# A change to a kernel

A Trainium2 kernel in Tile. Each change is traced through the code before it is run; then its result is given, and at the end why.

## The inputs

From the reference program:

~~~python
D_MODEL = 1024
BATCH = 1
SEQ = 512
DEPTH = 2
HEAD_DIM = 64
ROPE_THETA = 10000.0
NORM_EPS = 1e-6
QUERY_BLOCK = 128
N_MEM = 256
SWA_HEADS = 8
SWA_KV_HEADS = 2
SWA_WINDOW = 128
NSA_HEADS = 8
NSA_KV_GROUPS = 2
NSA_CMP_BLOCK = 32
NSA_CMP_STRIDE = 16
NSA_SEL_BLOCK = 64
NSA_N_SEL = 16
NSA_WINDOW = 512
NSA_FORCE_BONUS = 1e4
MLA_HEADS = 8
MLA_Q_RANK = 384
MLA_KV_RANK = 256
MLA_NOPE_DIM = 64
MLA_ROPE_DIM = 32
MLA_V_DIM = 64
XATTN_HEADS = 4
XATTN_HEAD_DIM = 128
D_FF = -(-8 * D_MODEL // (3 * 256)) * 256
N_BRANCH = 3
IN_SPLITS = (
    SWA_HEADS * HEAD_DIM, SWA_KV_HEADS * HEAD_DIM, SWA_KV_HEADS * HEAD_DIM,
    NSA_HEADS * HEAD_DIM,
    NSA_KV_GROUPS * HEAD_DIM, NSA_KV_GROUPS * HEAD_DIM,
    NSA_KV_GROUPS * HEAD_DIM, NSA_KV_GROUPS * HEAD_DIM,
    NSA_KV_GROUPS * HEAD_DIM, NSA_KV_GROUPS * HEAD_DIM,
    NSA_HEADS * 3,
    MLA_Q_RANK, MLA_KV_RANK, MLA_ROPE_DIM,
    N_BRANCH * D_MODEL,
)
D_IN = sum(IN_SPLITS)
~~~

The reference program's inputs, by name, type and shape:

~~~text
x: float32 [1, 512, 1024]
mem: float32 [1, 256, 1024]
positions: int32 [1, 512]
norm_mix: float32 [2, 1024]
w_in: float32 [2, 1024, 5816]
swa_sinks: float32 [2, 8]
nsa_pe_k: float32 [2, 32, 64]
nsa_pe_v: float32 [2, 32, 64]
nsa_wk1: float32 [2, 2048, 64]
nsa_wk2: float32 [2, 64, 64]
nsa_wv1: float32 [2, 2048, 64]
nsa_wv2: float32 [2, 64, 64]
mla_q_norm: float32 [2, 384]
mla_w_q_b: float32 [2, 384, 768]
mla_kv_norm: float32 [2, 256]
mla_w_kv_b: float32 [2, 256, 1024]
w_br_a: float32 [2, 512, 1024]
w_br_b: float32 [2, 512, 1024]
w_br_c: float32 [2, 512, 1024]
w_out: float32 [2, 1024, 1024]
norm_xattn: float32 [2, 1024]
norm_mem: float32 [2, 1024]
w_xq: float32 [2, 1024, 512]
w_xkv: float32 [2, 1024, 1024]
w_xo: float32 [2, 512, 1024]
norm_ffn: float32 [2, 1024]
w_gate_up: float32 [2, 1024, 5632]
w_down: float32 [2, 2816, 1024]
norm_final: float32 [1024]
~~~

## The kernel

This version passes the check below. Parts that the changes do not touch are left out, as marked.

~~~python
from contextlib import ExitStack
import numpy as np
import concourse.bass as bass
import concourse.tile as tile
from concourse import mybir
F32 = mybir.dt.float32
F32R = mybir.dt.float32r
I32 = mybir.dt.int32
AF = mybir.ActivationFunctionType
OP = mybir.AluOpType
AX = mybir.AxisListType
PSUM = bass.MemoryType.PSUM
DRAM = bass.MemoryType.DRAM
S, D, DEPTH, NMEM = 512, 1024, 2, 256
KT = D // 128
# ... lines 16 to 22 left out
TWO_PI = 2 * np.pi
# ... lines 24 to 26 left out
T_KS, T_KW, T_VS, T_VW, T_BQ = 9, 10, 11, 12, 13
T_GA, T_CQA, T_CKV, T_GB, T_GC = 17, 25, 28, 30, 38
N_WIN = 46
G_MIX, G_X, G_MEM, G_FFN, G_Q, G_KV, G_LAYER = 0, 8, 16, 24, 32, 35, 37
G_FINAL = DEPTH * G_LAYER
def limbs():
    out, rest = [], TWO_PI
# ... lines 34 to 41 left out
STAGE = None
FLUSH = "flush"
# ... lines 44 to 49 left out
def skew(tasks):
    active = []
    for task in tasks:
        if task is FLUSH:
            while active:
                active = yield from advance(active)
            continue
        more = yield from stage(task)
        active = yield from advance(active)
        if more:
            active.append(task)
    while active:
        active = yield from advance(active)
# ... lines 63 to 87 left out
def drain(stream):
    for _ in stream:
        pass
# ... lines 91 to 103 left out
class Trunk:
    def __init__(self, ctx, tc, a, plan):
        self.plan, self.order, self.used, self.loaded, self.halved = plan, [], 0, 0, 0
        self.raw, self.ready, self.kept = {}, {}, ()
        self.tc, self.nc, self.a = tc, tc.nc, a
        self.vcols, self.pact, self.lags = 6, 0, (1, 3)
        self.ratio = (3.0, 2.0, 2.0, 2.0)
        self.sh = ctx.enter_context(tc.tile_pool(name="shared", bufs=1))
        self.ps = ctx.enter_context(tc.tile_pool(name="psum", bufs=2, space=PSUM))
        self.dr = ctx.enter_context(tc.tile_pool(name="dram", bufs=1, space=DRAM))
    def tmp(self, shape=(128, 512), dt=F32):
        return self.sh.tile(list(shape), dt, name="tmp", tag="tmp", bufs=5)
    def mm(self, n=512):
        return self.ps.tile([128, 512], F32, name="mm", tag="mm", bufs=3)[:, :n]
    def tt(self, out, a, b, op, eng=None):
        (eng or self.nc.vector).tensor_tensor(out=out, in0=a, in1=b, op=op)
    def split(self, hi, lo, src, scale=None, eng=None):
        nc = self.nc
        if scale is None:
            nc.scalar.copy(hi, src)
            (eng or nc.vector).tensor_tensor(out=lo, in0=src, in1=hi.bitcast(F32), op=OP.subtract)
        else:
            nc.scalar.activation(hi, src, AF.Copy, scale=scale)
            nc.vector.scalar_tensor_tensor(lo, src, scale, hi.bitcast(F32), op0=OP.mult, op1=OP.subtract)
    def unit(self, *src, nblk=8):
        i = self.used
        self.used += 1
        if self.plan is None:
            self.order.append((src, nblk))
            return NULL, NULL
        assert self.plan[i] == (src, nblk)
        self.load(i + 1)
        self.halve(i)
        return self.ready.pop(i)
# ... lines 138 to 142 left out
    def ahead(self):
# ... lines 144 to 146 left out
    def load(self, last, cuts=1):
        while self.loaded <= min(last, len(self.plan) - 1):
            src, nblk = self.plan[self.loaded]
            raw = self.sh.tile([128, 1024], F32, name="wraw", tag="wraw", bufs=2)
            n = nblk * 128 // cuts
            for j in range(cuts):
                self.nc.sync.dma_start(raw[:, j * n:j * n + n], self.a[src[0]][src[1:]][:, j * n:j * n + n])
            self.raw[self.loaded] = raw
            self.loaded += 1
    def halve(self, last, cuts=1):
        nc = self.nc
        while self.halved <= min(last, len(self.plan) - 1):
            i = self.halved
            raw, n = self.raw.pop(i), self.plan[i][1] * 128
            if self.plan[i][0] in self.kept:
                wh, wl = (self.ff.tile([128, n], F32R, name=f"k{t}", tag=f"k{t}", bufs=KT) for t in "hl")
            else:
                wh = self.sh.tile([128, 1024], F32R, name="wh", tag="wh", bufs=2)
                wl = self.sh.tile([128, 1024], F32R, name="wl", tag="wl", bufs=2)
            n //= cuts
            c = self.vcols * n // 8
# ... lines 168 to 175 stand in the diff
        nc = self.nc
        wh, wl = w
        for i, b in enumerate(blocks):
            c = slice(b * 128, b * 128 + 128)
            xh, xl = x[i]
            nc.tensor.matmul(ps, wh[:, c], xh, start=i == 0, stop=False)
            nc.tensor.matmul(ps, wh[:, c], xl, start=False, stop=False)
            nc.tensor.matmul(ps, wl[:, c], xh, start=False, stop=i == len(blocks) - 1)
            if i == ahead:
                self.ahead()
            yield 650
    def proj(self, src, x, n=512):
        w = self.unit(*src, nblk=len(x))
        ps = self.mm(n)
        yield from self.mm3(ps, w, range(len(x)), x, ahead=1)
        return ps
    def norm_begin(self, n=512, eng=None, pool=None):
        return {"n": n, "acc": None, "x": [], "eng": eng or self.nc.gpsimd, "pool": pool or self.sh}
    def norm_tile(self, st, xt, eng=None, end=False):
        nc, n = self.nc, st["n"]
        if st["acc"] is None:
            sq = st["acc"] = st["pool"].tile([128, n], F32, name="acc", tag="acc", bufs=2 if n == 256 and st["pool"] is not self.sh else 1)
            new = True
        else:
            sq = self.tmp()[:, :n]
            new = False
        if eng is None:
            nc.scalar.activation(sq, xt, AF.Square)
        else:
            self.tt(sq, xt, xt, OP.mult, eng)
        if end:
            st["end"] = sq
        elif not new:
            self.tt(st["acc"], st["acc"], sq, OP.add, st["eng"])
    def norm_split(self, st, xk, k, g0):
        h = self.sh.tile([128, 512], F32R, name=f"xh{k}", tag=f"xh{k}", bufs=1)
        lo = self.sh.tile([128, 512], F32R, name=f"xl{k}", tag=f"xl{k}", bufs=1)
        self.split(h, lo, xk, self.gains[:, g0 + k:g0 + k + 1])
        st["x"].append((h, lo))
    def norm_end(self, st, dim, out, pool=None):
# ... lines 216 to 222 stand in the diff
            if "end" in st:
                nc.tensor.matmul(ps[:, j:j + 1], st["end"][:, c], self.ones[:, 0:1], start=False, stop=True)
        yield 250
        sd = self.sh.tile([128, 4], F32, name="st", tag="st", bufs=8)[:, :nb]
        nc.scalar.activation(sd, ps, AF.Sqrt, scale=1.0 / dim, bias=self.eps)
        nc.vector.reciprocal(sd, sd)
        shape = [128, nb, 128]
# ... lines 230 to 236 stand in the diff
        nc.scalar.copy(r, ps)
        out["r"] = r
    def av_tile(self, n=256):
        return self.ps.tile([128, 512], F32, name="av", tag="av", bufs=1)[:, :n]
    def rows(self, src, n):
        if self.plan is None:
            return NULL
        return bass.AP(tensor=src.tensor, offset=src.offset, ap=[[0, 128], [1, n]])
    def consts(self):
        nc, sh = self.nc, self.sh
        self.gains = sh.tile([128, G_FINAL + 8], F32, name="gains")
        nc.sync.dma_start(self.gains, self.a["gains"])
        self.eps = sh.tile([128, 1], F32, name="eps")
        nc.vector.memset(self.eps, EPS)
        self.sqrt = sh.tile([128, 1], F32, name="sqrt")
        self.ones = sh.tile([128, 128], F32, name="ones")
        nc.vector.memset(self.ones, 1.0)
        self.ident = sh.tile([128, 128], F32, name="ident")
        nc.gpsimd.affine_select(out=self.ident, in_=self.ones, pattern=[[1, 128]], base=0, channel_multiplier=-1,
                                compare_op=OP.is_equal, fill=0.0)
        self.causal = sh.tile([128, 512], F32, name="causal")
# ... lines 258 to 260 left out
        self.window = sh.tile([128, 256], F32, name="window")
# ... lines 262 to 265 left out
                                channel_multiplier=1, compare_op=OP.is_ge, fill=-BIG)
        self.cmask = sh.tile([128, NQ, 32], F32, name="cmask")
        nc.vector.memset(self.cmask, 0.0)
        nc.gpsimd.affine_select(out=self.cmask, in_=self.cmask, pattern=[[128, NQ], [-16, 32]], base=-31,
# ... lines 270 to 276 stand in the diff
        self.posf = sh.tile([128, 512], F32, name="rstd", tag="rstd", bufs=2)
        nc.vector.tensor_copy(self.posf, pi)
        sk = sh.tile([128, DEPTH * 8], F32, name="sinks")
        nc.sync.dma_start(sk, self.rows(self.a["sinks"], DEPTH * 8))
        self.sinks = sk
        self.nsink = sh.tile([128, DEPTH * 8], F32, name="nsink")
# ... lines 283 to 289 stand in the diff
        for c in limbs():
# ... lines 291 to 304 stand in the diff
        return out
    def swap(self, f):
        s = self.tmp()
        for q in (0, 64):
# ... lines 309 to 311 left out
    def rotate(self, f, s):
        t = self.tmp()
        self.tt(s, s, self.sin, OP.mult, self.nc.gpsimd)
        self.tt(t, f, self.cos, OP.mult)
        self.tt(t, t, s, OP.add)
        return t
    def q_tiles(self, qr):
        q = self.at.tile([128, 2, 512], F32R, name="q", tag="q", bufs=2)
        nc = self.nc
        nc.scalar.copy(q[0:64, 0], qr[0:64])
        nc.scalar.copy(q[64:128, 1], qr[64:128])
        self.tt(q[64:128, 0], qr[0:64], q[0:64, 0].bitcast(F32), OP.subtract)
        self.tt(q[0:64, 1], qr[64:128], q[64:128, 1].bitcast(F32), OP.subtract)
        return q
    def k_tiles(self, kr):
        k = self.at.tile([128, 3, 512], F32R, name="k", tag="k", bufs=2)
        nc = self.nc
        nc.scalar.copy(k[0:64, 0], kr[0:64])
        nc.scalar.copy(k[64:128, 1], kr[64:128])
        self.tt(k[0:64, 2], kr[0:64], k[0:64, 0].bitcast(F32), OP.subtract)
        self.tt(k[64:128, 2], kr[64:128], k[64:128, 1].bitcast(F32), OP.subtract)
        nc.scalar.copy(k[64:128, 0], kr[0:64])
        nc.scalar.copy(k[0:64, 1], kr[64:128])
        return k
    def v_split(self, tp):
        nc = self.nc
        v = self.at.tile([128, 2, 4, 128], F32R, name="v", tag="v", bufs=2)
        src = tp.rearrange("p b (g d) -> p g b d", g=2)
        for g in range(2):
            h = v[:, g, :, 64 * g:64 * g + 64]
            nc.scalar.copy(h, src[:, g])
            self.tt(v[:, g, :, 64 - 64 * g:128 - 64 * g], src[:, g], h.bitcast(F32), OP.subtract)
# ... lines 344 to 346 left out
        for j in range(n):
            self.nc.tensor.transpose(tp[:, j], src[:, j * 128:j * 128 + 128], self.ident)
        return tp[:, :n]
# ... lines 350 to 356 stand in the diff
        s = self.swap(f)
        yield STAGE
        yield 0
        yield STAGE
        box["q", t] = self.q_tiles(self.rotate(f, s))
    def k_task(self, src, x, n, box, key):
        ps = yield from self.proj(src, x)
# ... lines 364 to 369 left out
        box[key] = self.k_tiles(self.rotate(f, s))
    def v_task(self, src, x, n, box, key):
        ps = yield from self.proj(src, x)
# ... lines 373 to 378 left out
        box[key] = self.v_split(tp)
    class Half:
        def __init__(self, o, scores, blocks, mask, scale, value, after, av=None, pre=None, last=True, init=3e38,
                     sink=None, gate=None):
# ... lines 383 to 391 left out
        def peak(self, i):
            o, n = self.o, 128 * len(self.blocks[i])
            p = self.p[i] = o.pp.tile([128, 512], F32, name="p", tag="p", bufs=o.pbufs)[:, :n]
            st = self.st[i] = o.sh.tile([128, 4], F32, name="st", tag="st", bufs=8)
            o.nc.vector.tensor_tensor_reduce(out=p, in0=self.ps.pop(i), in1=self.mask(self.blocks[i]),
                                             scale=-self.scale, scalar=self.init, op0=OP.add, op1=OP.min,
# ... lines 398 to 432 left out
                self.av["ps"] = self.o.av_tile()
# ... lines 434 to 453 left out
    def attend(self, jobs):
        q, done, out = [], [], []
        ls, lt = self.lags
        def step(new):
# ... lines 458 to 473 left out
            if done and not (len(q) > lt and q[-lt] is not None and q[-lt][0] is done[0]):
                h = done.pop(0)
                cost += h.values()
                if h.last:
                    out.append(lambda: h.after(h.av["ps"]))
            q.append(new)
# ... lines 480 to 489 left out
    def out_half(self, of, av, g, half):
        m = slice(64 * g, 64 * g + 64)
        x = slice(64 - 64 * g, 128 - 64 * g)
        c = slice(256 * half, 256 * half + 256)
        t = self.tmp()
# ... lines 495 to 501 stand in the diff
            q, k = box["q", t], box["k"]
            def f(ps, i, bl):
                qs = slice((2 * half + i) * 128, (2 * half + i) * 128 + 128)
                ks = slice(bl[0] * 128, bl[0] * 128 + 128 * len(bl))
                m = slice(64 * g, 64 * g + 64)
                nc.tensor.matmul(ps, q[:, g, qs], k[:, g, ks], start=True, stop=False)
                nc.tensor.matmul(ps, q[m, g, qs], k[m, 2, ks], start=False, stop=True)
                return 220
            return f
        for t in range(4):
            yield lambda t=t: ("q", t) in box
            of.append(self.of_tile())
            for g in range(2):
                h = l * 8 + t + 4 * g
                for half in range(2):
                    blocks = [[b for b in (i - 1, i) if b >= 0] for i in (2 * half, 2 * half + 1)]
                    yield self.Half(self, scores(t, g, half), blocks, lambda bl: self.window[:, 256 - 128 * len(bl):],
                                    SC64, lambda u, b, g=g: [(box["v"][:, g, b], u.ph), (box["v"][:, g, b], u.pl)],
                                    lambda ps, o=of[t], g=g, half=half: self.out_half(o, ps, g, half),
                                    init=self.nsink[:, h:h + 1], sink=self.sinks[:, h:h + 1])
    def compress_task(self, l, x, n, i, b):
        nc, at = self.nc, self.at
        ps = yield from self.proj(("w_in", l, (T_KC, T_VC)[i]), x)
# ... lines 525 to 547 left out
        ps = self.av_tile()[0:64, 0:64]
# ... lines 549 to 558 left out
        if i == 0:
# ... lines 560 to 565 left out
            nc.scalar.copy(kb[0:64, 0:32], ps[0:64, 0:32])
            nc.scalar.copy(kb[64:128, 32:64], ps[64:128, 32:64])
            b["kb"] = kb
        else:
            ps = self.av_tile()[0:64, 0:64]
# ... lines 571 to 573 left out
            vb = at.tile([64, 2, 128], F32R, name="vb", tag="vb", bufs=1)
            nc.vector.tensor_copy(vb, self.causal[0:64, 0:256].rearrange("p (g d) -> p g d", g=2))
            for g in range(2):
                rows = slice(32 * g, 32 * g + 32)
                h = vb[rows, g, 64 * g:64 * g + 64]
                nc.scalar.copy(h, ps[rows])
                self.tt(vb[rows, g, 64 - 64 * g:128 - 64 * g], ps[rows], h.bitcast(F32), OP.subtract)
            b["vb"] = vb
    def misc_task(self, l, x, n, b):
        nc, at = self.nc, self.at
        ps = yield from self.proj(("w_in", l, T_MISC), x)
        yield STAGE
        misc = self.evac(ps, n["r"])
        yield STAGE
# ... lines 588 to 603 stand in the diff
        qf = b["f", t]
        ps = self.ps.tile([128, 4, 64], F32, name="s", tag="s", bufs=2)
        for i in range(NQ):
            nc.tensor.matmul(ps[:, i], qf[:, i * 128:i * 128 + 128], b["kb"], start=True, stop=True)
        yield 1700
        c = at.tile([128, NQ, 2, 32], F32, name="c", tag="c", bufs=1)
        for g in range(2):
            self.tt(c[:, :, g], ps[:, :, 32 * g:32 * g + 32], self.cmask, OP.add)
        st = at.tile([128, NQ, 2], F32, name="cst", tag="cst", bufs=2)
        sm = at.tile([128, NQ, 2], F32, name="cst", tag="cst", bufs=2)
        nc.vector.tensor_reduce(st, c, axis=AX.X, op=OP.max)
        nc.vector.tensor_scalar(st, st, GUARD, None, op0=OP.max)
        bc = [128, NQ * 2, 32]
        cf = c.rearrange("p q g c -> p (q g) c")
        self.tt(cf, cf, st.rearrange("p q g -> p (q g)")[:, :, None].to_broadcast(bc), OP.subtract)
        nc.scalar.activation(c, c, AF.Exp, scale=SC64)
        yield STAGE
        nc.vector.tensor_reduce(sm, c, axis=AX.X, op=OP.add)
        nc.vector.tensor_scalar(sm, sm, 1e-30, None, op0=OP.max)
        nc.vector.reciprocal(sm, sm)
        for g in range(2):
            h = 3 * (t + 4 * g)
            self.tt(sm[:, :, g:g + 1], sm[:, :, g:g + 1], b["gate"][:, :, h:h + 1], OP.mult)
        self.tt(cf, cf, sm.rearrange("p q g -> p (q g)")[:, :, None].to_broadcast(bc), OP.mult)
        yield STAGE
        tp = self.ps.tile([128, 4, 128], F32, name="tp", tag="tp", bufs=2)
        for i in range(NQ):
            nc.tensor.transpose(tp[0:64, i], c[:, i].rearrange("p g c -> p (g c)"), self.ident)
        yield 430
        pc = at.tile([64, 2, 512], F32R, name="pc", tag="m4", bufs=3)
        self.split(pc[:, 0], pc[:, 1], tp[0:64].rearrange("p a b -> p (a b)"))
        b["pc", t] = pc
    def jobs_b(self, b, of):
        nc = self.nc
        def scores(t, key, g, half):
            q, k = b["q", t], b[key]
            def f(ps, i, bl):
                qs = slice((2 * half + i) * 128, (2 * half + i) * 128 + 128)
                ks = slice(0, 128 * len(bl))
# ... lines 643 to 653 left out
        for t in range(4):
            yield lambda t=t: ("pc", t) in b and ("q", t) in b
            of.append(self.of_tile())
            for g in range(2):
                h = t + 4 * g
                for half in range(2):
                    av = {}
                    blocks = [list(range(i + 1)) for i in (2 * half, 2 * half + 1)]
                    for br, k, v in ((1, "ks", "vs"), (2, "kw", "vw")):
                        gate = [b["gate"][:, 2 * half + i, h * 3 + br:h * 3 + br + 1] for i in range(2)]
                        yield self.Half(self, scores(t, k, g, half), blocks,
                                        lambda bl: self.causal[:, 512 - 128 * len(bl):], SC64,
                                        lambda u, bb, g=g, v=v: [(b[v][:, g, bb], u.ph), (b[v][:, g, bb], u.pl)],
                                        lambda ps, o=of[t], g=g, half=half: self.out_half(o, ps, g, half), av=av,
                                        pre=(lambda ps, t=t, g=g, half=half: add_cmp(ps, t, g, half)) if br == 1 else None,
                                        last=br == 2, gate=gate)
# ... lines 670 to 682 stand in the diff
            o = self.at.tile([128, 2, 512], F32R, name="lat", tag="lat", bufs=5)
# ... lines 684 to 725 stand in the diff
            q, k, _ = box[h]
            def f(ps, i, bl):
                qs = slice((2 * half + i) * 128, (2 * half + i) * 128 + 128)
                ks = slice(0, 128 * len(bl))
                nc.tensor.matmul(ps, q[0:96, 0, qs], k[0:96, 0, ks], start=True, stop=False)
                nc.tensor.matmul(ps, q[0:96, 0, qs], k[0:96, 1, ks], start=False, stop=False)
                nc.tensor.matmul(ps, q[0:96, 1, qs], k[0:96, 0, ks], start=False, stop=True)
                return 165 * len(bl)
            return f
        for h in range(8):
            yield lambda h=h: h in box
            if h % 2 == 0:
                of.append(self.of_tile())
            v = box[h][2]
            for half in range(2):
                blocks = [list(range(i + 1)) for i in (2 * half, 2 * half + 1)]
                yield self.Half(self, scores(h, half), blocks, lambda bl: self.causal[:, 512 - 128 * len(bl):], SC96,
                                lambda u, b, v=v: [(v[:, b], u.ph), (v[:, b], u.pl)],
                                lambda ps, o=of[h // 2], g=h % 2, half=half: self.out_half(o, ps, g, half))
    def merge_tasks(self, l, x, n, br, of, done=None):
# ... lines 746 to 761 left out
        def product(i):
            if i % 2 == 0:
                ws[i // 2] = self.unit("w_br", l, br, i // 2)
            w = ws[i // 2]
            b0 = 4 * (i % 2)
            ps = self.mm()
            yield from self.mm3(ps, w, range(b0, b0 + 4), os, ahead=1 if i % 2 else None)
            yield STAGE
            t = ts.pop(i)
            if br == 0:
                m = self.mx.tile([128, 512], F32, name="mg", tag="mg", bufs=8)
                self.mg.append(m)
                nc.vector.scalar_tensor_tensor(m, t, 1.0, ps, op0=OP.add, op1=OP.mult)
            else:
                m = self.mg[i]
                nc.vector.scalar_tensor_tensor(t, t, 1.0, ps, op0=OP.add, op1=OP.mult)
                self.tt(m, m, t, OP.add, nc.gpsimd)
            if done is not None:
                yield STAGE
                done(m)
        out = [halves()]
        for i in range(0, 8, 2):
            out += [gate(i), gate(i + 1), product(i), product(i + 1)]
        return out
    def layer(self, l, st, n, xsrc, last):
        nc, tc = self.nc, self.tc
        x = st["x"]
        with ExitStack() as xstack:
            with tc.tile_pool(name=f"mix{l}", bufs=1, reuse_waits="tile") as self.mx:
                self.mg = []
# ... lines 792 to 805 stand in the diff
                    t = xp.tile([128, 512], F32, name=f"x{k}")
                    nc.sync.dma_start(t, xsrc[:, k])
                    xt.append(t)
# ... lines 809 to 814 stand in the diff
                        o = wo.tile([128, 2, 512], F32R, name="mo", tag="mo", bufs=8)
                        self.split(o[:, 0], o[:, 1], m, self.half)
                        ms.append((o[:, 0], o[:, 1]))
                    st = self.norm_begin()
                    def out_task(i):
                        ps = yield from self.proj(("w_out", l, i), ms)
                        yield STAGE
                        self.tt(xt[i], xt[i], ps, OP.add)
                        self.norm_split(st, xt[i], i, l * G_LAYER + G_X)
                        self.norm_tile(st, xt[i])
                    mt = self.merge_tasks(l, x, n, 2, oc, done)
                    drain(skew(mt[:3] + mem["prep"][0:4] + mt[3:9] + mem["prep"][4:8] + mt[9:] + mem["prep"][8:]
                               + [mem["kv"](0), mem["kv"](1), FLUSH] + [out_task(i) for i in range(KT)]
                               + [mem["kv"](2), mem["kv"](3), FLUSH]))
            with tc.tile_pool(name=f"xa{l}", bufs=1, reuse_waits="tile") as xa:
                st, n = self.cross(l, st, xt, xa, mem)
# ... lines 831 to 838 stand in the diff
        fill = skew([self.misc_task(l, x, n, b), self.q_task(w(T_AQ + 2), x, n, a, 2),
                     self.compress_task(l, x, n, 1, b), self.q_task(w(T_AQ + 3), x, n, a, 3),
# ... lines 841 to 867 stand in the diff
        nc = self.nc
        st, n, mt = self.norm_begin(NMEM), {}, []
        out = {"k": {}, "v": {}}
        def prep(k):
# ... lines 872 to 877 left out
            self.split(o[:, 0], o[:, 1], f, self.gains[:, c:c + 1])
            self.norm_tile(st, f)
            mt.append((o[:, 0], o[:, 1]))
        def kv(i):
            ps = yield from self.proj(("w_xkv", l, i), mt, NMEM)
            yield STAGE
            f = self.tmp()[:, :NMEM]
            self.tt(f, ps, n["r"], OP.mult)
            if i < 4:
                o = pool.tile([128, 2, NMEM], F32R, name="xk", tag="xk", bufs=4)
                self.split(o[:, 0], o[:, 1], f)
                out["k"][i] = o
            else:
                yield STAGE
                tp = self.tp4(f, 2)
                yield 220
                yield STAGE
                o = self.at.tile([128, 2, 2, 128], F32R, name="xv", tag="xv", bufs=4)
                self.split(o[:, 0], o[:, 1], tp)
                out["v"][i - 4] = o
# ... lines 898 to 900 left out
    def cross(self, l, st, xt, xa, mem):
        nc = self.nc
        self.at = xa
        x, n, qs, os = st["x"], {}, {}, {}
        self.pp, self.pn, self.pb, self.pbufs = xa, 2, 4, 5
        def q_task(i):
            ps = yield from self.proj(("w_xq", l, i), x)
            yield STAGE
            f = self.evac(ps, n["r"])
            o = xa.tile([128, 2, 512], F32R, name="xq", tag="xq", bufs=4)
            self.split(o[:, 0], o[:, 1], f)
            qs[i] = o
# ... lines 913 to 937 left out
        drain(skew([self.norm_end(st, D, n), q_task(0), q_task(1), mem["kv"](4)]))
# ... lines 939 to 941 left out
        st, n = self.norm_begin(), {}
# ... lines 943 to 953 left out
        drain(skew([out_task(i) for i in range(KT)]))
        return st, n
    def ffn(self, l, st, n, xt, ff, last):
        nc = self.nc
        x = st["x"]
        st2, n2 = self.norm_begin(), {}
# ... lines 960 to 983 left out
        tasks, f0 = [self.norm_end(st, D, n)], 0
        for part, kn in enumerate(FFN_PARTS):
            new = [t for j in range(f0, f0 + kn) for t in (gate(j), up(j, part))]
            if part:
                tasks += new[:1] + [down(i, part - 1) for i in range(KT)] + new[1:]
            else:
                tasks += new
            f0 += kn
        if not last:
            drain(skew(tasks + [FLUSH] + [down(i, len(FFN_PARTS) - 1) for i in range(KT)]))
            return st2, n2
        self.ff, self.kept = ff, [("w_d2", l, i) for i in range(KT)]
        ws, sh, rh = {}, [self.norm_begin(256, nc.vector, ff) for _ in range(2)], [{}, {}]
        def down_half(i, half):
            c = slice(256 * half, 256 * half + 256)
            if half == 0:
                ws[i] = self.unit("w_d2", l, i, nblk=FFN_PARTS[-1])
            ps = self.mm(256)
            yield from self.mm3(ps, ws[i], range(FFN_PARTS[-1]), [(h[:, c], o[:, c]) for h, o in hs[-1]],
                                ahead=1 if half == 0 else None)
            yield STAGE
            self.tt(xt[i][:, c], xt[i][:, c], ps, OP.add)
            if i == 0 and half == 0:
                nc.scalar.activation(self.sqrt, self.eps, AF.Sqrt)
            self.norm_tile(sh[half], xt[i][:, c], end=i == KT - 1)
# ... lines 1009 to 1015 stand in the diff
                nc.sync.dma_start(self.a["out"][:, i, c], t)
        tasks += [FLUSH] + [down_half(i, 0) for i in range(KT)]
        tasks += [down_half(0, 1), self.norm_end(sh[0], D, rh[0]), down_half(1, 1), down_half(2, 1), down_half(3, 1),
                  final(0)] + [down_half(i, 1) for i in range(4, KT)]
        drain(skew(tasks + [FLUSH, self.norm_end(sh[1], D, rh[1]), FLUSH, final(1)]))
# ... lines 1021 to 1026 left out
def build(ctx, tc, a, plan, depth):
    nc = tc.nc
    o = Trunk(ctx, tc, a, plan)
    o.half = o.sh.tile([128, 1], F32, name="half")
    st, n = o.norm_begin(eng=nc.vector), {}
    with tc.tile_pool(name="first", bufs=1, side="right", reuse_waits="tile") as fp:
        xs = []
        for k in range(KT):
            t = fp.tile([128, 512], F32, name=f"f{k}")
            nc.sync.dma_start(t, a["x"][:, k])
            xs.append(t)
# ... lines 1038 to 1052 left out
        st, n = o.layer(l, st, n, a["x"] if l == 0 else o.spill, l == depth - 1)
    return o
def _units(w, per):
    K, N = w.shape
    t = w.reshape(K // 128, 128, N // 128, 128).transpose(2, 1, 0, 3)
    t = t.reshape(N // 128 // per, per, 128, K // 128, 128).transpose(0, 2, 1, 3, 4)
    return t.reshape(N // 128 // per, 128, per * K)
def _columns():
    off = np.cumsum([0, 512, 128, 128, 512, 128, 128, 128, 128, 128, 128, 24, 384, 256, 32, 3072])
    aq, ak, av, bq, kc, vc, ks, vs, kw, vw, bg, cqa, ckv, ckr, gbr = off[:-1]
# ... lines 1063 to 1071 left out
    return np.concatenate(out)
def _pack(i):
    f = np.float32
    L = DEPTH
# ... lines 1076 to 1080 left out
    w_in = np.concatenate([i["w_in"], np.zeros((L, D, 1), f)], axis=2)
    a["w_in"] = np.stack([_units(w_in[l][:, cols], 1) for l in range(L)])
    pairs = np.concatenate([np.r_[64 * t:64 * t + 64, 64 * (t + 4):64 * (t + 4) + 64] for t in range(4)])
    a["w_br"] = np.stack([np.stack([_units(i["w_br_a"][l][pairs], 2), _units(i["w_br_b"][l][pairs], 2),
                                    _units(i["w_br_c"][l], 2)]) for l in range(L)])
    a["w_out"] = np.stack([_units(i["w_out"][l], 1) for l in range(L)])
    a["w_xq"] = np.stack([_units(i["w_xq"][l], 1) for l in range(L)])
    a["w_xkv"] = np.stack([_units(i["w_xkv"][l], 1) for l in range(L)])
    a["w_xo"] = np.stack([_units(i["w_xo"][l], 2) for l in range(L)])
    nf = sum(FFN_PARTS)
    gu = np.concatenate([np.r_[128 * j:128 * j + 128, (nf + j) * 128:(nf + j) * 128 + 128] for j in range(nf)])
    a["w_gu"] = np.stack([_units(i["w_gate_up"][l][:, gu], 1) for l in range(L)])
    full = 128 * 8
    a["w_d"] = np.stack([np.concatenate([_units(i["w_down"][l][p * full:(p + 1) * full], 1) for p in range(2)])
# ... lines 1095 to 1107 stand in the diff
    a["sinks"] = i["swa_sinks"].reshape(-1)
    g = []
    for l in range(L):
        for n in ("norm_mix", "norm_xattn", "norm_mem", "norm_ffn", "mla_q_norm", "mla_kv_norm"):
            g.append(i[n][l].reshape(-1, 128).T)
# ... lines 1113 to 1121 stand in the diff
    import concourse.tile as _tile
    from concourse.bass_utils import run_bass_kernel_spmd as _run
    nc = _bacc.Bacc("TRN2", target_bir_lowering=False, num_devices=1)
    arrays = _pack({k: np.asarray(v) for k, v in inputs.items()})
# ... lines 1126 to 1134 left out
    return np.ascontiguousarray(y.transpose(1, 0, 2).reshape(D, S).T).reshape(1, S, D)
~~~

## The check

Each version is built for the chip and then run in the instruction-level simulator with its race detector on. The run must end, and the outputs must be finite and agree with the reference within bounds. A version can fail by a data race, a semaphore race, a deadlock, NaN or inf, wrong values, a read of memory that it has not written, or a refusal by the build. The simulator fills memory that was never written with NaN and refuses most reads of bytes that still belong to an earlier tile. Tile gives a tile its slot at its first write; tiles of one tag take their slots in the order in which the code first writes them, while other ready work may be reordered; a deadlock over slots is found when the kernel is built. The race detector takes semaphore waits and drains, with what follows from them, as order. Queue order serves between TensorE's matmuls and transposes, except in the row-tile case below; on another engine it does not order a compute instruction's write after an earlier compute instruction's read, whatever the distance. It also counts as data races, when nothing orders them, two engines on one PSUM bank and 32-partition quadrant, reads included; two matmuls from different row tiles of one tiling mode into one bank and quadrant; and two Pool instructions in which different Q7 cores both read or both write the same 16 partitions, the cores being counted from each operand's start partition. A wait on an engine's compute instruction covers its earlier compute instructions. Most reads of SBUF or PSUM bytes last written under another tensor's name are refused, padding included.

## Change 1, to the kernel above

~~~diff
--- before.py
+++ after.py
@@ -168,8 +168,9 @@
             for j in range(0, cuts * n, n):
                 nc.scalar.copy(wh[:, j:j + n], raw[:, j:j + n])
                 self.tt(wl[:, j:j + c], raw[:, j:j + c], wh[:, j:j + c].bitcast(F32), OP.subtract)
-                self.tt(wl[:, j + c:j + n], raw[:, j + c:j + n], wh[:, j + c:j + n].bitcast(F32), OP.subtract,
-                        nc.gpsimd)
+                if c < n:
+                    self.tt(wl[:, j + c:j + n], raw[:, j + c:j + n], wh[:, j + c:j + n].bitcast(F32), OP.subtract,
+                            nc.gpsimd)
             self.ready[i] = (wh, wl)
             self.halved += 1
     def mm3(self, ps, w, blocks, x, ahead=None):
@@ -216,7 +217,7 @@
         nc, n = self.nc, st["n"]
         acc, nb = st["acc"], n // 128
         yield STAGE
-        ps = self.av_tile(nb)
+        ps = self.mm(nb)
         for j in range(nb):
             c = slice(j * 128, j * 128 + 128)
             nc.tensor.matmul(ps[:, j:j + 1], acc[:, c], self.ones[:, 0:1], start=True, stop="end" not in st)
@@ -230,7 +231,7 @@
         t = self.tmp()[:, :n]
         self.tt(t.rearrange("p (b c) -> p b c", b=nb), self.ident[:, None, :].to_broadcast(shape),
                 sd[:, :, None].to_broadcast(shape), OP.mult)
-        ps = self.av_tile(n)
+        ps = self.mm(n)
         nc.tensor.matmul(ps, self.ones, t, start=True, stop=True)
         yield 860
         r = (pool or self.sh).tile([128, n], F32, name="rstd", tag="rstd", bufs=1 if pool else 2)
@@ -270,7 +271,7 @@
                                 channel_multiplier=1, compare_op=OP.is_ge, fill=-BIG)
     def positions(self):
         nc, sh = self.nc, self.sh
-        self.freq = sh.tile([128, 5], F32, name="freq")
+        self.freq = sh.tile([128, 4], F32, name="freq")
         nc.sync.dma_start(self.freq, self.a["freq"])
         pi = self.tmp(dt=I32)
         nc.sync.dma_start(pi, self.rows(self.a["pos"], S))
@@ -283,7 +284,8 @@
         nc.vector.tensor_scalar(self.nsink, sk, -1.0, None, op0=OP.mult)
     def rope_tables(self, pool):
         nc, sh, fr = self.nc, self.sh, self.freq
-        ang, k, size, pe = (pool.tile([128, 512], F32, name=f"rope{i}") for i in range(4))
+        ang, k, size = (pool.tile([128, 512], F32, name=f"rope{i}") for i in range(3))
+        pe = [pool.tile([128, 512], F32, name=f"pe{i}") for i in range(2)]
         nc.vector.tensor_scalar(ang, self.posf, fr[:, 0:1], None, op0=OP.mult)
         nc.vector.tensor_scalar(k, ang, 1.0 / TWO_PI, MAGIC, op0=OP.mult, op1=OP.add)
         nc.vector.tensor_scalar(k, k, MAGIC, None, op0=OP.subtract)
@@ -291,14 +293,16 @@
             nc.vector.scalar_tensor_tensor(ang, k, -c, ang, op0=OP.mult, op1=OP.add)
         nc.vector.tensor_scalar(ang, ang, 3.1415925, -3.1415925, op0=OP.min, op1=OP.max)
         nc.vector.scalar_tensor_tensor(size, ang, -1.0, ang, op0=OP.mult, op1=OP.max)
-        for q in range(4):
-            nc.sync.dma_start(pe[64 + 16 * q:80 + 16 * q], (size if q < 2 else ang)[0:32:2])
+        for i in range(2):
+            for q in range(8):
+                nc.sync.dma_start(pe[i][16 * q:16 * q + 16], (size, ang)[i][0:32:2])
         self.sin = sh.tile([128, 512], F32, name="sin")
         nc.scalar.activation(self.sin, ang, AF.Sin, scale=fr[:, 1:2])
         self.cos = sh.tile([128, 512], F32, name="cos")
         nc.scalar.activation(self.cos, size, AF.Sin, scale=-1.0, bias=fr[:, 2:3])
-        self.tpe = sh.tile([128, 512], F32, name="tpe")
-        nc.scalar.activation(self.tpe[64:128], pe[64:128], AF.Sin, scale=fr[64:128, 3:4], bias=fr[64:128, 4:5])
+        self.cpe, self.spe = (sh.tile([128, 512], F32, name=t) for t in ("cpe", "spe"))
+        nc.scalar.activation(self.cpe, pe[0], AF.Sin, scale=-1.0, bias=fr[:, 2:3])
+        nc.scalar.activation(self.spe, pe[1], AF.Sin, scale=fr[:, 3:4])
     def evac(self, ps, r, out=None):
         out = out if out is not None else self.tmp()
         self.tt(out, ps, r, OP.mult)
@@ -350,7 +354,7 @@
     def q_task(self, src, x, n, box, t, keep=False):
         ps = yield from self.proj(src, x)
         yield STAGE
-        f = self.at.tile([128, 512], F32, name="qf", tag="qf", bufs=2) if keep else self.tmp()
+        f = self.at.tile([128, 512], F32, name="qf", tag="qf", bufs=1) if keep else self.tmp()
         self.evac(ps, n["r"], f)
         if keep:
             box["f", t] = f
@@ -495,7 +499,7 @@
         self.nc.scalar.copy(t[m, :256], av[x])
         self.tt(of[m, c], av[m], t[m, :256], OP.add)
     def of_tile(self):
-        return self.mx.tile([128, 512], F32, name="of", tag="of", bufs=4)
+        return self.mx.tile([128, 512], F32, name="of", tag="of", bufs=3)
     def jobs_a(self, l, box, of):
         nc = self.nc
         def scores(t, g, half):
@@ -588,16 +592,15 @@
         tp = self.tp4(misc)
         yield 430
         t, u = self.tmp(), self.tmp()
-        self.tt(t[64:96], misc[64:96], self.tpe[64:96], OP.mult)
-        self.tt(u[64:96], misc[96:128], self.tpe[96:128], OP.mult)
+        self.tt(t[64:96], misc[64:96], self.cpe[64:96], OP.mult)
+        self.tt(u[64:96], misc[96:128], self.spe[96:128], OP.mult)
         self.tt(t[64:96], t[64:96], u[64:96], OP.add)
         yield STAGE
         gt = at.tile([128, 4, 24], F32, name="gate", tag="gate", bufs=1)
         nc.scalar.activation(gt, tp[:, :, 0:24], AF.Tanh, scale=0.5)
         nc.vector.tensor_scalar(gt, gt, 1.0, 0.5, op0=OP.add, op1=OP.mult)
-        kp = self.kpe
-        nc.scalar.copy(kp[64:96, 0], t[64:96])
-        self.tt(kp[64:96, 1], t[64:96], kp[64:96, 0].bitcast(F32), OP.subtract)
+        nc.scalar.copy(self.kpe[64:96], t[64:96])
+        self.tt(self.kpe[96:128], t[64:96], self.kpe[64:96].bitcast(F32), OP.subtract)
         b["gate"] = gt
     def cmp_task(self, b, t):
         nc, at = self.nc, self.at
@@ -670,13 +673,14 @@
     def latent_task(self, l, x, n, st, fs, t):
         ps = yield from self.proj(("w_in", l, t), x)
         yield STAGE
-        f = self.at.tile([128, 512], F32, name="lf", tag="lf", bufs=3)
+        f = self.pp.tile([128, 512], F32, name="lf", tag="lf", bufs=5)
         self.evac(ps, n["r"], f)
         self.norm_tile(st, f)
         fs.append(f)
-    def latent_end(self, l, st, fs, g0, out):
-        n2 = {}
-        yield from self.norm_end(st, len(fs) * 128, n2)
+    def latent_end(self, l, st, fs, g0, out, n2=None):
+        if n2 is None:
+            n2 = {}
+            yield from self.norm_end(st, len(fs) * 128, n2)
         yield STAGE
         for i, f in enumerate(fs):
             self.tt(f, f, n2["r"], OP.mult)
@@ -684,42 +688,64 @@
             c = l * G_LAYER + g0 + i
             self.split(o[:, 0], o[:, 1], f, self.gains[:, c:c + 1])
             out.append((o[:, 0], o[:, 1]))
-    def head_tasks(self, l, h, lq, lkv, box):
+    def pe_tasks(self, l, lq, out):
+        nc, w = self.nc, []
+        def pe(t):
+            if t == 0:
+                w.append(self.unit("w_mpe", l, nblk=6))
+            ps = self.mm()
+            yield from self.mm3(ps, w[0], range(3 * t, 3 * t + 3), lq, ahead=1 if t else None)
+            yield STAGE
+            f, s = self.tmp(), self.tmp()
+            nc.scalar.copy(f, ps)
+            for q in range(0, 128, 32):
+                nc.sync.dma_start(s[q:q + 16], f[q + 16:q + 32])
+                nc.sync.dma_start(s[q + 16:q + 32], f[q:q + 16])
+            yield STAGE
+            yield 0
+            yield STAGE
+            r = self.pp.tile([128, 512], F32, name="lf", tag="lf", bufs=5)
+            self.tt(s, s, self.spe, OP.mult, nc.gpsimd)
+            self.tt(r, f, self.cpe, OP.mult)
+            self.tt(r, r, s, OP.add)
+            out.append(r)
+        return [pe(0), pe(1)]
+    def pair_tasks(self, l, p, lq, lkv, pe, box):
         nc, at = self.nc, self.at
-        w, out = [], {}
-        def kv():
-            w.append(self.unit("w_mla", l, h, nblk=5))
+        w, fs, ks, vs = [], [], {}, {}
+        def kv(g):
             ps = self.mm()
-            yield from self.mm3(ps, w[0], range(3, 5), lkv)
+            yield from self.mm3(ps, w[0], range(3 + 2 * g, 5 + 2 * g), lkv, ahead=1 if g else None)
             yield STAGE
             f = self.tmp()
             nc.scalar.copy(f, ps)
             yield STAGE
             tp = self.tp4(f)
             yield 430
-            k = out["k"] = at.tile([128, 2, 512], F32R, name="k", tag="k", bufs=2)
-            nc.gpsimd.tensor_copy(k[64:96, 0], self.kpe[64:96, 0].bitcast(F32))
-            nc.gpsimd.tensor_copy(k[64:96, 1], self.kpe[64:96, 1].bitcast(F32))
+            k = ks[g] = self.kc[g]
             self.split(k[0:64, 0], k[0:64, 1], f[0:64])
             yield STAGE
-            v = out["v"] = at.tile([128, 4, 128], F32R, name="v", tag="v", bufs=2)
-            g = h % 2
+            v = vs[g] = at.tile([128, 4, 128], F32R, name="v", tag="v", bufs=2)
             self.split(v[:, :, 64 * g:64 * g + 64], v[:, :, 64 - 64 * g:128 - 64 * g], tp[:, :, 64:128])
-        def query():
+        def product():
+            w.append(self.unit("w_mla", l, p, nblk=7))
             ps = self.mm()
-            yield from self.mm3(ps, w[0], range(3), lq, ahead=1)
-            yield STAGE
-            f, u = self.tmp(), self.tmp()
-            nc.scalar.copy(f[0:64], ps[0:64])
-            self.tt(f[64:96], ps[64:96], self.tpe[64:96], OP.mult)
-            self.tt(u[64:96], ps[96:128], self.tpe[96:128], OP.mult)
-            self.tt(f[64:96], f[64:96], u[64:96], OP.add)
-            yield STAGE
-            q = at.tile([128, 2, 512], F32R, name="q", tag="q", bufs=2)
-            self.split(q[0:96, 0], q[0:96, 1], f[0:96])
-            yield STAGE
-            box[h] = (q, out["k"], out["v"])
-        return [kv(), query()]
+            yield from self.mm3(ps, w[0], range(3), lq)
+            yield STAGE
+            for g in range(2):
+                f = self.tmp()
+                h = 2 * p + g
+                nc.scalar.copy(f[0:64], ps[64 * g:64 * g + 64])
+                nc.scalar.copy(f[64:96], pe[h // 4][32 * (h % 4):32 * (h % 4) + 32])
+                fs.append(f)
+        def query(g):
+            yield 0
+            yield STAGE
+            q = at.tile([128, 2, 512], F32R, name="q", tag="q", bufs=3)
+            self.split(q[0:96, 0], q[0:96, 1], fs[g][0:96])
+            yield STAGE
+            box[2 * p + g] = (q, ks[g], vs[g])
+        return [product(), kv(0), query(0), kv(1), query(1)]
     def jobs_c(self, box, of):
         nc = self.nc
         def scores(h, half):
@@ -792,14 +818,18 @@
                 oa, ob, oc, b = [], [], [], {}
                 a = {}
                 with tc.tile_pool(name=f"pp{l}", bufs=1, reuse_waits="tile") as self.pp:
-                    self.pn, self.pb, self.pbufs = 4, 2, 5
-                    self.kpe = self.pp.tile([128, 2, 512], F32R, name="kpe")
+                    self.pn, self.pb, self.pbufs = 4, 2, 3
+                    self.kpe = self.pp.tile([128, 512], F32R, name="kpe")
                     with tc.tile_pool(name=f"ab{l}", bufs=1, reuse_waits="tile") as self.at:
-                        self.mixers_ab(l, x, n, a, b, oa, ob, st)
+                        sq, skv, fq, fk, nkv = self.norm_begin(), self.norm_begin(), [], [], {}
+                        lat = [self.latent_task(l, x, n, skv, fk, T_CKV + i) for i in range(2)]
+                        lat += [self.norm_end(skv, 256, nkv)]
+                        lat += [self.latent_task(l, x, n, sq, fq, T_CQA + i) for i in range(3)]
+                        self.mixers_ab(l, x, n, a, b, oa, ob, st, lat)
                     with tc.tile_pool(name=f"c{l}", bufs=1, reuse_waits="tile") as self.at:
                         lq, lkv, c = [], [], {}
                         mb = iter(self.merge_tasks(l, x, n, 1, ob))
-                        self.mixer_c(l, x, n, lq, lkv, c, oc, mb)
+                        self.mixer_c(l, x, n, lq, lkv, c, oc, mb, sq, skv, fq, fk, nkv)
                 xp = xstack.enter_context(tc.tile_pool(name=f"x{l}", bufs=1, side="right", reuse_waits="tile"))
                 xt = []
                 for k in range(KT):
@@ -809,6 +839,7 @@
                 mp = ExitStack()
                 mpool = mp.enter_context(tc.tile_pool(name=f"mem{l}", bufs=1, side="right", reuse_waits="tile"))
                 with tc.tile_pool(name=f"wo{l}", bufs=1, reuse_waits="tile") as wo:
+                    self.vcols = 8
                     mem = self.memory(l, mpool)
                     ms = []
                     def done(m):
@@ -831,8 +862,9 @@
             mp.close()
             with tc.tile_pool(name=f"ff{l}", bufs=1, reuse_waits="tile") as ff:
                 return self.ffn(l, st, n, xt, ff, last)
-    def mixers_ab(self, l, x, n, a, b, oa, ob, st):
+    def mixers_ab(self, l, x, n, a, b, oa, ob, st, lat):
         w = lambda t: ("w_in", l, t)
+        self.vcols = 5
         drain(skew([self.norm_end(st, D, n), self.k_task(w(T_AK), x, n, a, "k"), self.v_task(w(T_AV), x, n, a, "v"),
                     self.q_task(w(T_AQ), x, n, a, 0), self.compress_task(l, x, n, 0, b),
                     self.q_task(w(T_AQ + 1), x, n, a, 1)]))
@@ -841,27 +873,31 @@
                      self.k_task(w(T_KS), x, n, b, "ks"), self.v_task(w(T_VS), x, n, b, "vs"),
                      self.q_task(w(T_BQ), x, n, b, 0, True)])
         weave(self.attend(self.jobs_a(l, a, oa)), fill, self.ratio[0])
+        self.vcols = 6
         ma = self.merge_tasks(l, x, n, 0, oa)
         drain(skew([self.k_task(w(T_KW), x, n, b, "kw"), self.v_task(w(T_VW), x, n, b, "vw"), ma.pop(0), FLUSH,
                     self.cmp_task(b, 0), ma[0], self.q_task(w(T_BQ + 1), x, n, b, 1, True)]))
         fill = skew([ma[1], ma[2], ma[3], self.cmp_task(b, 1)] + ma[4:6]
                     + [self.q_task(w(T_BQ + 2), x, n, b, 2, True)] + ma[6:8] + [self.cmp_task(b, 2)] + ma[8:10]
-                    + [self.q_task(w(T_BQ + 3), x, n, b, 3, True)] + ma[10:12] + [self.cmp_task(b, 3)] + ma[12:])
+                    + [self.q_task(w(T_BQ + 3), x, n, b, 3, True)] + ma[10:12] + [self.cmp_task(b, 3)] + lat[:2] + ma[12:14]
+                    + lat[2:3] + ma[14:] + lat[3:])
         weave(self.attend(self.jobs_b(b, ob)), fill, self.ratio[1])
-    def mixer_c(self, l, x, n, lq, lkv, c, oc, mb):
-        sq, skv = self.norm_begin(), self.norm_begin()
-        fq, fk = [], []
-        lat = [self.latent_task(l, x, n, skv, fk, T_CKV + i) for i in range(2)]
-        lat2 = [self.latent_task(l, x, n, sq, fq, T_CQA + i) for i in range(3)]
-        drain(skew(lat + [next(mb), next(mb), self.latent_end(l, skv, fk, G_KV, lkv)] + lat2
-                   + [next(mb), self.latent_end(l, sq, fq, G_Q, lq), next(mb), next(mb),
-                      FLUSH] + self.head_tasks(l, 0, lq, lkv, c) + [next(mb)]))
+    def mixer_c(self, l, x, n, lq, lkv, c, oc, mb, sq, skv, fq, fk, nkv):
+        nc = self.nc
+        pe = []
+        self.kc = [self.at.tile([128, 2, 512], F32R, name=f"k{g}") for g in range(2)]
+        for k in self.kc:
+            for i in range(2):
+                nc.gpsimd.tensor_copy(k[64:96, i], self.kpe[64 + 32 * i:96 + 32 * i].bitcast(F32))
+        drain(skew([self.latent_end(l, skv, fk, G_KV, lkv, nkv), next(mb), next(mb), self.latent_end(l, sq, fq, G_Q, lq),
+                    next(mb), next(mb), next(mb), FLUSH] + self.pe_tasks(l, lq, pe)
+                   + self.pair_tasks(l, 0, lq, lkv, pe, c) + [next(mb)]))
         tasks = []
         rest = list(mb)
-        for h in range(1, 8):
-            tasks += self.head_tasks(l, h, lq, lkv, c)
-            k = len(rest) // (8 - h)
-            tasks += rest[:k]
+        for p in range(1, 4):
+            new = self.pair_tasks(l, p, lq, lkv, pe, c)
+            k = len(rest) // (4 - p)
+            tasks += new[:3] + rest[:k // 2] + new[3:] + rest[k // 2:k]
             rest = rest[k:]
         weave(self.attend(self.jobs_c(c, oc)), skew(tasks + rest), self.ratio[2])
     def memory(self, l, pool):
@@ -1009,7 +1045,7 @@
         def final(half):
             yield 0
             for i in range(KT):
-                t = self.tmp()[:, :256]
+                t = ff.tile([128, 256], F32, name="fin", tag="fin", bufs=8)
                 c, g = slice(256 * half, 256 * half + 256), G_FINAL + i
                 nc.vector.scalar_tensor_tensor(t, xt[i][:, c], self.gains[:, g:g + 1], rh[half]["r"], op0=OP.mult,
                                                op1=OP.mult)
@@ -1095,13 +1131,15 @@
                          for l in range(L)])
     a["w_d2"] = np.stack([_units(i["w_down"][l][2 * full:], 1) for l in range(L)])
     r = np.arange
-    qc = np.concatenate([96 * h + np.r_[0:96, 80:96, 64:80] for h in range(8)])
+    pec = np.concatenate([96 * h + r(64, 96) for h in range(8)])
     m = []
     for l in range(L):
-        q = _units(i["mla_w_q_b"][l][:, qc], 1)
-        kv = _units(i["mla_w_kv_b"][l], 1)
-        m.append(np.concatenate([q, kv], axis=2))
+        q = i["mla_w_q_b"][l]
+        nope = _units(q[:, np.setdiff1d(r(768), pec)], 1)
+        kv = _units(i["mla_w_kv_b"][l], 2)
+        m.append(np.concatenate([nope, kv], axis=2))
     a["w_mla"] = np.stack(m)
+    a["w_mpe"] = np.concatenate([_units(i["mla_w_q_b"][l][:, pec], 2) for l in range(L)])
     a["nsa_w1"] = np.stack([i["nsa_wk1"], i["nsa_wv1"]], axis=1).reshape(L, 2, 16, 128, 64).transpose(0, 1, 3, 2, 4)
     a["nsa_pe"] = np.stack([i["nsa_pe_k"], i["nsa_pe_v"]], axis=1).reshape(L, 2, 16, 128).transpose(0, 1, 3, 2)
     a["nsa_w2"] = np.stack([np.concatenate([i[w], i[w]], axis=2) for w in ("nsa_wk2", "nsa_wv2")], axis=1)
@@ -1113,9 +1151,8 @@
     g.append(i["norm_final"].reshape(-1, 128).T)
     a["gains"] = np.concatenate(g, axis=1)
     p = r(128)
-    quarter, low = np.full(128, np.pi / 2), p < 96
-    a["freq"] = np.stack([10000.0 ** (-(p % 32) / 32), np.where(p % 64 < 32, -1.0, 1.0), quarter,
-                          np.where(p < 112, -1.0, 1.0), np.where(low, quarter, 0.0)], axis=1).astype(f)
+    a["freq"] = np.stack([10000.0 ** (-(p % 32) / 32), np.where(p % 64 < 32, -1.0, 1.0), np.full(128, np.pi / 2),
+                          np.where(p % 32 < 16, -1.0, 1.0)], axis=1).astype(f)
     return {k: np.ascontiguousarray(v) for k, v in a.items()}
 def kernel(**inputs):
     import concourse.bacc as _bacc
~~~

### Trace

1. Hunks in order.
- `halve`: the Pool subtract now runs only `if c < n`.
- `norm_end`: both PSUM tiles move from tag `av` (1 buffer) to `mm` (3).
- `positions`, `rope_tables`, `_pack`: `freq` has 4 columns; `tpe` becomes full-height `cpe` and `spe`, fed by 16 DMAs.
- `q_task`: `qf` drops to 1 buffer. `of_tile`: `of` drops to 3.
- `misc_task`: `kpe` becomes [128,512], hi half at partitions 64:96, lo at 96:128.
- `latent_task`, `latent_end`: `lf` moves to `pp` with 5 buffers; an optional ready norm is accepted.
- `pe_tasks`, `pair_tasks` replace `head_tasks`; `w_mla` is 7 blocks per head pair, `w_mpe` is new; K tiles become the persistent `self.kc`; `q` gets 3 buffers.
- `layer`, `mixers_ab`, `mixer_c`: `pbufs` 3, latents run in the fill of `jobs_b`, `vcols` 8, 5 and 6.
- `final`: tag `fin` in `ff`, 8 buffers of [128,256].

2. `halve`. With `vcols` 8, `c = self.vcols * n // 8` equals n, so the Vector subtract covers everything and the empty Pool slice is skipped. With 5 and n = 1024, c = 640, and Pool takes 640:1024. All the columns of `wl` that `mm3` uses are written each time.

3. Rope. `fr` columns read are 0 to 3, all present. `pe[i][16*q:16*q+16]` for q = 0..7 fills partitions 0 to 127. Row 16q+j holds the angle of row 2j, frequency 10000^(-j/16). `cpe` is sin(pi/2 - size) and `spe` has sign -1 for p % 32 < 16. At 64:96 and 96:128 these equal the old `tpe`.

4. `misc_task`. `misc[96:128]` and `spe[96:128]` share a start quadrant. `self.tt(self.kpe[96:128], t[64:96], self.kpe[64:96].bitcast(F32), ...)` has both inputs at 64 and only its output at 96, so the VectorE hang condition on inputs in different quadrants, in the Trainium skill's Vector engine page, is not met. In `mixer_c`, the Pool copies read 64:96 and 96:128 and both write `k[64:96, i]`. Counted from each operand's start, the same cores write the same partitions, and the two reads are disjoint. The bytes are written under the name `kpe` before these reads.

5. Packing. `np.setdiff1d(r(768), pec)` leaves 512 no-position columns in head order, so unit p holds heads 2p and 2p+1 over 3 K blocks. `_units(w_kv_b, 2)` gives two heads of 2 blocks each. Width is 384 + 512 = 896 = 7*128. `kv(g)` uses blocks 3+2g and 4+2g, right for its head. `w_mpe` is [2,128,768]; `pe(t)` uses 3t..3t+2, giving heads 4t..4t+3. `pe[h // 4][32 * (h % 4):...]` matches, and ScalarE copies it to 64:96 of `f`. `f` rows 0:96 are all written before `fs[g][0:96]` is read.

6. Python order in the first pair: pe0, pe1, product, kv0, query0, kv1, query1. pe0 appends `r` in its fourth stage, during the advance after kv0's first stage. Product's second stage runs in that same advance but later in `active`, so `pe[0]` exists. kv0 sets `vs[0]` in its fourth stage in the advance where query0 reaches `box[...]`, again kv0 first. kv1 and query1 keep the same distance. `pe[1]` is needed only from p = 2.

7. Norms. `acc` has 1 buffer in the shared pool. The sq accumulator is first written by `lat[3]`'s second stage, after `norm_end(skv)` has emitted its matmuls on the skv one. `rstd` has 2: `n["r"]` and `nkv["r"]`; the sq one comes after `latent_end(skv)` has read `nkv`. No cycle. `norm_end` on `mm` is a plain bank with three slots; its single-column groups open and close one after another.

8. `qf` with one buffer. `cmp_task(b, t)` emits its matmuls on `qf` in its first stage. `q_task(t+1)` stands later in every list, and writes `qf` only in its second stage. The rotation of `q_task(t)` is also emitted by then: q_task(1) is drained before the next fill, and several tasks separate the others. Closed.

9. `lf`: two fk, three fq, then two `r`. The last two need slots that `latent_end(skv)` frees, emitted earlier. `p` with 3: by `lt = 3` the transposes lag by 3, so s-1, s-2 and s-3 are live when step s begins, three tiles, and the tile of s has to wait for one of them. The step body is left out; nothing printed needs a fourth.

10. Weights: `wh` has 2 buffers, yet `w_mla` is held over `rest[:k // 2]`. After six `next(mb)` the rest holds 11: g3, p2, p3, g4, g5, ... At p = 1, k = 3 and only g3 lies between; at p = 2, k = 4 and g4, g5 lie between, at p = 3 g6, g7. Does g5 need the slot of `w_mla`, whose last reader kv(1) comes later in code? Slots come from a free pool, and g4's slot is freed by g4's matmuls, which precede g5's. Thus g5 gets a slot with `w_mla` still resident. Slower, not stuck.

11. `of` with 3 buffers. `jobs_a` writes four tiles, and the readers, in `halves()`, stand after the weave. The fourth write must wait for one of the first three to be released. A read of `oa[0]` depends on `oa[0]` and on its own destination, and other ready work may be reordered, so it can run while the fourth write waits. A cycle needs that destination to depend on later out-halves: `tmp` is ordered and `av` has one slot, so the second out-half for t = 3 and every later `tmp` wait too. For `ob` the destination may wait on the last products of branch A, some emitted near the end of the fill. The lines of `halves` and `gate` are left out, so the cycle cannot be shown.

12. `kc`. `kv(g)` of pair p+1 writes `self.kc[g]`, the very tile that heads of pair p read. Tile orders accesses in code order, so values are right only if those scores are emitted before the split. For pair 1, the split into `kc[0]` follows product (1950), kv0 (1300), g3 (5200) and 430: about 8900 of fill. Head 0's four scores cost 165*(1+2+3+4) = 1650 plus little. With `ratio[2]` = 2.0 read as fill per attend cost, 8900 of fill meets about 4450 of attend, past those scores. For `kc[1]`, about 13200 of fill meets 6600, against roughly 4200 for head 1. Later pairs have two gates between, so the margin grows. The weave is left out; the estimate holds by a modest margin. The first kc fill, and partitions 64:96 staying unchanged, are sound.

13. Space. Changes in the phase of pool `ab` roughly cancel: `lf` +10 KiB in `pp`, `p` -4, `kpe` -2, `qf` -2, `of` -2, `spe` +2. The total cannot be formed. `fin` adds 8 KiB to `ff`, whose total is also unseen.

14. Weighing. No certain fault was found. The riskiest accesses are the rewrites of `kc`, closed only by task placement (`tasks += new[:3] + rest[:k // 2] + new[3:] + rest[k // 2:k]`), and the fourth `of` tile, which needs reordering past the weave. If the version fails, a slot deadlock is the likelier way, then wrong values. The forecast is that it passes.

Verdict before the run: it passes the check (chance of passing: 62 in 100).

### Result

The version passed the check.

## Why change 1 passed

A near version deadlocked:

~~~text
DeadlockException: Deadlock detected!
Tile av_3325 (needed by I-3326, InstMatmult from kernel.py::223) is waiting for a slot of tag 'av' (without tag= or offset=, a tile's tag is its name) of pool 'psum' (bufs=1); all of that tag's slots are held by av_3255.
Tile s_3429 (needed by I-3430, InstMatmult from kernel.py::647) is waiting for a slot of tag 's' (without tag= or offset=, a tile's tag is its name) of pool 'psum' (bufs=2); all of that tag's slots are held by s_3344, s_3376.
[cut]
~~~

From that version to this one:

~~~diff
--- before.py
+++ after.py
@@ -218,5 +218,5 @@
         acc, nb = st["acc"], n // 128
         yield STAGE
-        ps = self.av_tile(nb)
+        ps = self.mm(nb)
         for j in range(nb):
             c = slice(j * 128, j * 128 + 128)
@@ -232,5 +232,5 @@
         self.tt(t.rearrange("p (b c) -> p b c", b=nb), self.ident[:, None, :].to_broadcast(shape),
                 sd[:, :, None].to_broadcast(shape), OP.mult)
-        ps = self.av_tile(n)
+        ps = self.mm(n)
         nc.tensor.matmul(ps, self.ones, t, start=True, stop=True)
         yield 860
~~~

The riskiest move is `norm_end(skv, 256, nkv)`, now `lat[2:3]` in the fill woven with `self.attend(self.jobs_b(b, ob))`. In `jobs_b` one `av = {}` serves both branches of a half, with `last=br == 2`. So the single slot of `av` stays taken from the first branch's values until the second branch's are added and `out_half` has read the sum.

With `ps = self.av_tile(nb)` the norm asks for that slot in mid-fill. The near version's message shows the wait: `av_3325`, needed by the matmul `I-3326`, waits while `av_3255` holds the only slot. Counted from the hunk header, kernel.py::223 is the first matmul of `norm_end`. `s_3429` then waits for two held score tiles. Likely `av_3255` is an open `jobs_b` accumulator whose remaining matmuls come later in code; the message does not name its writer, and the weave is left out.

`ps = self.mm(nb)` and `ps = self.mm(n)` take the norm to three slots that the open accumulator of the attention woven beside it does not hold; the merge products read only an earlier branch's. Before the change the latent norms ran inside a `drain` in `mixer_c`, where no attention was woven. The deciding rule, one slot per live tile, slots of one tag taken in the order of first writes, and a deadlock over slots found when the kernel is built, comes from the message and the check; the sharing comes from the code.

On a chip. No chip run of this version is shown, and a pass in the simulator leaves that open.

The trace in hindsight. The forecast was right, but step 7 closed the decisive place without its reason. It notes "a plain bank with three slots" and "No cycle", and never asks what held `av` while the fill ran; the open `av` across two branches of `jobs_b` is missing. Recounted and holding: 896 columns, 17 merge tasks with 11 left, 8880 of fill, 1650 of scores.

Steps 9, 11, 12 and 13 rested on left-out lines, and step 12 also on a guess about the weave's ratio. The result settles, for the build and simulator, the three `of` and `p` slots, the space, and the `kc` rewrites that step 12 called modest in margin.

To carry over. When a task is moved into a fill woven with another stream, check each single-buffer tag it uses against tiles the other stream keeps open across several steps, here a PSUM accumulator shared by two attention branches.
